# A change to a kernel

A Trainium2 kernel in Tile. Each change is traced through the code before it is run; then its result is given, and at the end why.

## The inputs

From the reference program:

~~~python
D_MODEL = 1024
BATCH = 1
SEQ = 512
DEPTH = 1
DEC_BATCH = 8
DEC_SEQ = 16
PAST_LEN = 256
CHUNK = 64
EPS = 1e-6
D_FF = 2816
RET_HEADS = 8
RET_DK = 64
RET_DV = 64
MLA_HEADS = 8
MLA_Q_LORA = 384
MLA_KV_LORA = 256
MLA_NOPE = 64
MLA_ROPE = 32
MLA_DQK = MLA_NOPE + MLA_ROPE
MLA_DV = 64
ROPE_BASE = 10000.0
Q_BLOCK = 128
SSM_HEADS = 16
SSM_HEADDIM = 64
SSM_D_INNER = SSM_HEADS * SSM_HEADDIM
SSM_GROUPS = 2
SSM_STATE = 128
CONV_W = 4
CONV_DIM = SSM_D_INNER + 2 * SSM_GROUPS * SSM_STATE
D_MIX = RET_HEADS * RET_DV + MLA_HEADS * MLA_DV + SSM_D_INNER
RET_COLS = 2 * RET_HEADS * RET_DK + 2 * RET_HEADS * RET_DV
MLA_COLS = MLA_Q_LORA + MLA_KV_LORA + MLA_ROPE
SSM_COLS = SSM_D_INNER + CONV_DIM + SSM_HEADS
IN_COLS = RET_COLS + MLA_COLS + SSM_COLS
kernel_name = 'hymba_style_retention_mla_ssd_streaming_step'
~~~

The reference program's inputs, by name, type and shape:

~~~text
x_prompt: float32 [1, 512, 1024]
x_sample: float32 [8, 16, 1024]
cache_mla_ckv: float32 [1, 8, 256, 256]
cache_mla_krope: float32 [1, 8, 256, 32]
state_ret: float32 [1, 8, 8, 64, 64]
state_ssm: float32 [1, 8, 16, 64, 128]
state_conv: float32 [1, 8, 3, 1536]
ffn1_norm: float32 [1, 1024]
ffn1_wgu: float32 [1, 1024, 5632]
ffn1_wd: float32 [1, 2816, 1024]
mix_norm: float32 [1, 1024]
w_in: float32 [1, 1024, 5296]
ret_norm: float32 [1, 8, 64]
mla_q_norm: float32 [1, 384]
mla_kv_norm: float32 [1, 256]
mla_w_uq: float32 [1, 384, 768]
mla_w_ukv: float32 [1, 256, 1024]
mla_q_gain: float32 [1, 96]
mla_k_gain: float32 [1, 96]
ssm_conv_w: float32 [1, 4, 1536]
ssm_conv_b: float32 [1, 1536]
ssm_dt_bias: float32 [1, 16]
ssm_a_log: float32 [1, 16]
ssm_d: float32 [1, 16]
ssm_norm: float32 [1, 2, 512]
w_out: float32 [1, 2048, 1024]
ffn2_norm: float32 [1, 1024]
ffn2_wgu: float32 [1, 1024, 5632]
ffn2_wd: float32 [1, 2816, 1024]
~~~

## The kernel

This version passes the check below. Parts that the changes do not touch are left out, as marked.

~~~python
import numpy as np
import concourse.bacc as bacc
import concourse.bass as bass
import concourse.tile as tile
from concourse import bass_utils, mybir
from contextlib import ExitStack, contextmanager
from concourse.masks import make_identity
F32 = mybir.dt.float32
F32R = mybir.dt.float32r
I32 = mybir.dt.int32
AF = mybir.ActivationFunctionType
ALU = mybir.AluOpType
AX = mybir.AxisListType
PSUM = bass.MemoryType.PSUM
P = 128
D = 1024
NK = 8
SEQ = 512
DB = 8
DS = 16
T = SEQ + DB * DS
NT = T // P
H2 = T // 2
DFF = 2816
NF = DFF // P
GROUPS = (4, 4, 4, 4, 4, 2)
PSLOT = (0, 1, 2, 5, 3, 6, 4)
TCKW = dict(schedule_with_timeline_sim=True)
PAST = 256
EPS = 1e-6
RH = 8
MH = 8
SH = 16
NX = 12
CQ, CKV, CR = 384, 256, 32
PREW = SEQ + 3 + DB * (DS + 3)
NEG = -1.0e30
C_U = 0
C_TRI = 256
C_BM = 512
C_RCOS = C_BM + DB
C_RSIN = C_RCOS + NT * 32
C_QSC = C_RSIN + NT * 32
C_KSC = C_QSC + 16
C_CDEC = C_KSC + 16
C_MCOS = C_CDEC + 8
C_MSIN = C_MCOS + NT * 16
C_PCOS = C_MSIN + NT * 16
C_PSIN = C_PCOS + 32
C_W = C_PSIN + 32
R_DTB, R_ALOG, R_SSMD, R_QG, R_KG, R_KVN = 0, 16, 32, 48, 80, 112
R_W = R_KVN + CKV
K_F1, K_MX, K_F2, K_QN, K_SN, K_RN, K_CW, K_CB = 0, 8, 16, 24, 27, 35, 39, 87
K_W = K_CB + NX
def constants():
# ... lines 56 to 73 left out
    lg = np.log(1.0 - 2.0 ** (-5.0 - np.arange(RH)))
    for s, (idx, n) in enumerate(((i, P), (i % DS, DS))):
        c[:, C_QSC + 8 * s:C_QSC + 8 * s + 8] = np.exp(lg[None, :] * (idx[:, None] + 1.0))
        c[:, C_KSC + 8 * s:C_KSC + 8 * s + 8] = np.exp(-lg[None, :] * (idx[:, None] + 1.0)) * 64 ** -0.5
# ... lines 78 to 89 left out
def segment_constants():
    r = np.zeros((16, 8, P), np.float32)
    for k in range(16):
        r[k, k % 8] = -1.0
    l = np.zeros((2 * NT, T), np.float32)
    for t in range(NT):
        l[2 * t:2 * t + 2, t * P:(t + 1) * P] = 1.0
    return r.reshape(16, 8 * P), l
def tm_unit(w, cols):
    s = np.concatenate([w[:, a:b] for a, b in cols], axis=1)
    return s.reshape(NK, P, -1).transpose(1, 0, 2).reshape(P, -1)
def layout(i):
    a = {}
    x = np.concatenate([i["x_prompt"].reshape(SEQ, D), i["x_sample"].reshape(DB * DS, D)], axis=0)
    a["xT"] = x.T.reshape(NK, P, T).transpose(1, 0, 2)
    for n in ("1", "2"):
        w = i[f"ffn{n}_wgu"][0].reshape(NK, P, 2, NF, P)
        w = w.transpose(3, 1, 2, 0, 4).reshape(NF, P, 4, NK // 2, P)[:, :, [0, 1, 3, 2]]
        a["wgu" + n] = w.reshape(NF, P, 2 * NK * P)
        w = i[f"ffn{n}_wd"][0].reshape(NF, P, 4, 256)
        f0 = 0
        for gi, g in enumerate(GROUPS):
            a[f"wd{n}{gi}"] = w[f0:f0 + g].transpose(2, 1, 0, 3).reshape(4, P, g * 256)
            f0 += g
# ... lines 114 to 117 left out
    full += [[(256 * u, 256 * u + 256)] for u in range(8)]
    a["wint"] = np.stack([tm_unit(w, c) for c in full])
    a["winc"] = tm_unit(w, [(mo + 256, mo + CQ), (do, do + 16), (mo + CQ + CKV, mo + CQ + CKV + CR)])
    a["winx"] = np.stack([tm_unit(w, [(xo + 256 * u, xo + 256 * u + 256)]) for u in range(6)])
    w = i["w_out"][0]
    a["wos"] = w[1024:].reshape(NK, P, 2, 4, P).transpose(3, 1, 0, 2, 4).reshape(4, P, 2048)
    a["woa"] = w[:1024].reshape(NK, P, 4, 256).transpose(2, 1, 0, 3).reshape(4, P, 2048)
    a["wuq"] = i["mla_w_uq"][0].reshape(3, P, 2, 384).transpose(2, 1, 0, 3).reshape(2, P, 1152)
    w = i["mla_w_ukv"][0].reshape(2, P, MH, 2, 64)
# ... lines 127 to 142 left out
    def col(v):
        return v.reshape(-1, P).T
# ... lines 145 to 152 left out
OUTS = {
    "yT": (P, NK, T), "ckv": (P, NT, CKV), "krope": (P, NT, CR), "retp": (P, 4, 64), "rets": (P, DB, 4, 64),
    "ssmp": (P, 1024), "ssms": (DB, P, 1024), "convo": (P, NX, 27),
}
def unlayout(o):
    y = o["yT"].transpose(2, 1, 0).reshape(T, D)
    def toks(a):
        a = a.transpose(1, 0, 2).reshape(T, -1)
        return a[:SEQ].reshape(1, 1, SEQ, -1), a[SEQ:].reshape(1, DB, DS, -1)
# ... lines 162 to 172 left out
def body(tc, a):
    nc = tc.nc
    V, S, G, PE, Q = nc.vector, nc.scalar, nc.gpsimd, nc.tensor, nc.sync
    levels = {}
    level = [None]
    def prio(n):
        if level[0] is not None:
            levels[level[0]] = tc.cur_priority
        level[0] = n
        tc.cur_priority = levels.get(n, int((n + 1) * 100000))
    @contextmanager
    def urgent():
        cur = level[0]
        prio(-1)
        yield
        prio(cur)
    def pool(stack, name, bufs=1, **kw):
        return stack.enter_context(tc.tile_pool(name=name, bufs=bufs, reuse_waits="tile", **kw))
# ... lines 191 to 194 left out
    def bcol(ap, n):
        return ap.unsqueeze(2).broadcast_to([ap.shape[0], ap.shape[1], n])
    def brow(ap, n):
        return ap.unsqueeze(1).broadcast_to([ap.shape[0], n, ap.shape[1]])
    uid = [0]
    def nm(s):
        uid[0] += 1
        return f"{s}_{uid[0]}"
    cst = core.tile([P, C_W], F32, tag="cst", name="cst")
    rowp = core.tile([P, R_W], F32, tag="rowp", name="rowp")
    colp = core.tile([P, K_W], F32, tag="colp", name="colp")
    ident = core.tile([P, P], F32, tag="ident", name="ident")
    ones = core.tile([P, P], F32, tag="ones", name="ones")
# ... lines 208 to 210 left out
    rstd = core.tile([P, NT], F32, tag="rstd", name="rstd")
    rhalf = core.tile([P, NT], F32, tag="rhalf", name="rhalf")
    R_st = ExitStack()
    R = pool(R_st, "R1", side="right").tile([P, T], F32, tag="R", name="R")
    accs = [None]
    tri = cst[:, C_TRI:C_TRI + 2 * P].rearrange("p (s t) -> p s t", s=2)
    U = cst[:, C_U:C_U + 2 * P].rearrange("p (s t) -> p s t", s=2)
    bmask = cst[:, C_BM:C_BM + DB]
    mcos = cst[:, C_MCOS:C_MCOS + NT * 16].rearrange("p (t c) -> p t c", t=NT)
    msin = cst[:, C_MSIN:C_MSIN + NT * 16].rearrange("p (t c) -> p t c", t=NT)
    x_dr = [tc.dram_tile([P, T], F32, name=f"x_dr{k}") for k in range(NK)]
    def rsqrt(out, v, shape, tag, where=None):
        core = where or base
        y = core.tile(shape, F32, tag=tag + "y", name=nm(tag + "y"))
        hv = core.tile(shape, F32, tag=tag + "h", name=nm(tag + "h"))
        t = core.tile(shape, F32, tag=tag + "t", name=nm(tag + "t"))
        V.tensor_single_scalar(y.bitcast(I32), v.bitcast(I32), 1, op=ALU.logical_shift_right)
        V.tensor_scalar(y.bitcast(I32), y.bitcast(I32), -1, -550020641, op0=ALU.mult, op1=ALU.add)
        V.tensor_scalar_mul(hv, v, 0.5)
        for k in range(3):
            V.tensor_mul(t, y, y)
            V.tensor_mul(t, t, hv)
            V.scalar_tensor_tensor(out if k == 2 else y, t, 1.5, y, op0=ALU.subtract, op1=ALU.mult)
    class Cols:
        def __init__(self, tiles, starts):
            self.tiles, self.starts = tiles, starts
        def __getitem__(self, key):
            sl = key[1]
            i = max(j for j, c in enumerate(self.starts) if c <= sl.start)
            return self.tiles[i][:, sl.start - self.starts[i]:sl.stop - self.starts[i]]
    def split(raw, w):
        hv = ring.tile([P, 1024], F32R, tag="wh", name=nm("wh"), bufs=5)[:, :w]
        lv = ring.tile([P, 1024], F32R, tag="wl", name=nm("wl"), bufs=5)[:, :w]
        S.copy(hv, raw)
        V.tensor_sub(lv, raw, hv.bitcast(F32))
        return hv, lv
    def wunit(src, n, parts=None):
        hs, ls, starts = [], [], []
        with urgent():
            for c0, c1 in parts or ((0, n // 2), (n // 2, n)):
                raw = ring.tile([P, 1024], F32, tag="wr", name=nm("wr"))[:, :c1 - c0]
                Q.dma_start(out=raw, in_=src[:, c0:c1])
                hv, lv = split(raw, c1 - c0)
                hs.append(hv)
                ls.append(lv)
                starts.append(c0)
        return Cols(hs, starts), Cols(ls, starts)
    def sunit(src, where):
        a, b = slice(0, 512), slice(512, 1024)
        def part(raw, h, l):
            S.copy(h, raw)
            V.tensor_sub(l, raw, h.bitcast(F32))
        with urgent():
            ra = ring.tile([P, 1024], F32, tag="wr", name=nm("wr"))
            Q.dma_start(out=ra, in_=src[:, 0:1024])
            rb = ring.tile([P, 1024], F32, tag="wr", name=nm("wr"))
            Q.dma_start(out=rb, in_=src[:, 1024:2048])
            h1, l1 = split(ra, 1024)
            h2 = ring.tile([P, 1024], F32R, tag="wh", name=nm("wh"), bufs=5)
            l2 = ring.tile([P, 1024], F32R, tag="wl", name=nm("wl"), bufs=5)
# ... lines 271 to 275 left out
            h3 = where.tile([P, 1024], F32R, tag="sh", name=nm("sh"))
            l3 = where.tile([P, 1024], F32R, tag="sl", name=nm("sl"))
            part(rb, h3, l3)
            V.tensor_sub(ra[:, b], ra[:, b], rb[:, a])
            h4 = where.tile([P, 512], F32R, tag="s4h", name=nm("s4h"))
            l4 = where.tile([P, 512], F32R, tag="s4l", name=nm("s4l"))
            part(ra[:, b], h4, l4)
        src_of = ((h1, l1, a), (h1, l1, b), (h4, l4, a), (h2, l2, a), (h2, l2, b), (h3, l3, a), (h3, l3, b))
        return [(h[:, c], l[:, c]) for h, l, c in src_of]
    xh, xl = [None] * NK, [None] * NK
    def slot(k, where=None):
        xh[k] = (where or xt).tile([P, T], F32R, tag=f"xh{k}", name=nm(f"xh{k}"))
        xl[k] = (where or xt).tile([P, T], F32R, tag=f"xl{k}", name=nm(f"xl{k}"))
        return xh[k], xl[k]
    def norm_in(k, src, gcol, tmp):
        if k == 0:
            accs[0] = tmp.tile([P, T], F32, tag="acc", name=nm("acc"))
        acc = accs[0]
        h, l = slot(k)
        S.activation(h, src, AF.Copy, scale=gcol)
        V.scalar_tensor_tensor(l, src, gcol, h.bitcast(F32), op0=ALU.mult, op1=ALU.subtract)
        if k == 0:
            S.activation(acc, src, AF.Square)
        else:
            sq = tmp.tile([P, T], F32, tag="sq", name=nm("sq"), bufs=2)
            S.activation(sq, src, AF.Square)
            V.tensor_add(acc, acc, sq)
    def norm_stats(bank, tmp):
        ps = bank()
        acc = accs[0]
        for t in range(NT):
            PE.matmul(ps[:, 2 * t:2 * t + 2], acc[:, t * P:(t + 1) * P], ones[:, 0:2], start=True, stop=True)
        v = core.tile([P, NT], F32, tag="nv", name=nm("nv"))
        V.tensor_scalar(v, ps[:, 0:2 * NT].rearrange("p (t c) -> p t c", c=2)[:, :, 0], 1.0 / D, EPS, op0=ALU.mult, op1=ALU.add)
        rsqrt(rstd, v, [P, NT], "rn")
        V.tensor_scalar_mul(rhalf, rstd, 0.5)
    def spread(bank, dg, R):
        V.tensor_mul(dg.rearrange("p (t c) -> p t c", t=NT), brow(ident, NT), bcol(rstd, P))
        for hf in range(2):
            pr = bank()
            PE.matmul(pr[:, :H2], ones, dg[:, hf * H2:(hf + 1) * H2], start=True, stop=True)
            S.copy(R[:, hf * H2:(hf + 1) * H2], pr[:, :H2])
    def pair_tiles(where, tag, bufs):
        return (where.tile([P, 7, H2], F32R, tag=tag + "h", name=nm(tag + "h"), bufs=bufs),
                where.tile([P, 7, H2], F32R, tag=tag + "l", name=nm(tag + "l"), bufs=bufs))
    def ffn(n, xres, gofs, first, final, bank, pair, R):
# ... lines 322 to 327 left out
        def load(*ks):
            if first:
                with urgent():
                    for k in ks:
                        Q.dma_start(out=xres[k], in_=a["xT"][:, k, :])
        X = [None] * 4
        for q in (3, 2, 1, 0):
            X[q] = [xs.tile([P, 7, H2], F32R, tag=f"xs{c}{q}", name=nm("xs" + c)) for c in "lh"][::-1]
        load(0)
        h0, l0 = [None] * 2, [None] * 2
        for i in range(2):
            with urgent():
                raw = ring.tile([P, 1024], F32, tag="wr", name=nm("wr"))
                Q.dma_start(out=raw, in_=a["wgu" + n][0][:, i * 1024:(i + 1) * 1024])
                h0[i], l0[i] = split(raw, 1024)
            load(4) if i == 0 else load(1, 5, 2, 6, 3, 7)
        if first:
            Q.dma_start(out=cst, in_=a["cst"])
            Q.dma_start(out=rowp, in_=a["rowp"].broadcast_to([P, R_W]))
        def xtile(tag, dt=F32):
            return xt.tile([P, T], dt, tag=tag, name=nm(tag))
        def part(h, l, src):
            S.copy(h, src)
            V.tensor_sub(l, src, h.bitcast(F32))
        raws, B12 = [], []
        with urgent():
            for q in range(4):
                b1, b2 = (xtile(f"xh{2 * q + j}").rearrange("p (a b) -> p a b", a=2) for j in range(2))
                S.activation(b1.rearrange("p a b -> p (a b)"), xres[q], AF.Copy, scale=colp[:, gofs + q:gofs + q + 1])
                V.tensor_scalar_mul(b2.rearrange("p a b -> p (a b)"), xres[q + 4], colp[:, gofs + q + 4:gofs + q + 5])
                h, l = X[q]
                t = xtile(f"xl{q}", F32R).rearrange("p (a b) -> p a b", a=2)
                part(h[:, 0], l[:, 0], b1[:, 0])
                part(t[:, 0], t[:, 1], b1[:, 1])
# ... lines 362 to 364 left out
        ps = [pair(), pair()]
        for q in range(4):
            h, l = X[q]
            for k in range(2):
                for gu in range(2):
                    for hf in range(2):
                        o = (4 * (k ^ gu) + q) * P
                        x = (h[:, hf + 1], l[:, hf + 1]) if k else B12[q] if hf else (h[:, 0], l[:, 0])
                        w = h0[gu][:, o:o + P], l0[gu][:, o:o + P]
                        for i, (w_, x_) in enumerate(((w[0], x[0]), (w[0], x[1]), (w[1], x[0]))):
                            PE.matmul(ps[gu][:, hf, :H2], w_, x_, start=q == 0 and k == 0 and i == 0, stop=q == 3 and k == 1 and i == 2)
        acc = xtile("xl4")
        accs[0] = acc
        with urgent():
            for q in range(4):
# ... lines 380 to 384 left out
                V.tensor_sub(b2[:, 0], b2[:, 0], b2[:, 1])
                part(h[:, 3:5], l[:, 3:5], b1)
                part(h[:, 5:7], l[:, 5:7], b2)
            for k in range(NK):
                if k == 0:
                    S.activation(acc, xres[k], AF.Square)
                else:
                    sq = xtile(f"xl{5 + k % 2}")
                    S.activation(sq, xres[k], AF.Square)
                    G.tensor_add(acc, acc, sq)
            norm_stats(bank, None)
            spread(bank, xtile("xl7"), R)
        def scaled_silu(gt, hf):
            G.tensor_mul(gt[:, hf], gt[:, hf], R3[:, hf])
            S.activation(gt[:, hf], gt[:, hf], AF.Silu)
            G.tensor_mul(gt[:, hf], gt[:, hf], R3[:, hf])
        l_st = ExitStack()
        def emit(f, ut, acts):
            if f == NF - 1:
                x_st.close()
                lp = pool(l_st, f"la{n}", side="right")
                h2, l2 = (lp.tile([P, T], F32R, tag=c, name=nm(c)) for c in ("ah", "al"))
            else:
                i = f % 8 if f < NF - 2 else 7
                h2, l2 = xtile(f"xh{i}", F32R), xtile(f"xl{i}", F32R)
            part(h2, l2, ut.rearrange("p a b -> p (a b)"))
            acts.append((h2, l2))
        def act_tile(tag, shape):
            return act.tile(shape, F32, tag=tag, name=nm(tag))
        def first_unit(acts):
            gt, ut = act_tile("gt", [P, 2, H2]), act_tile("ut", [P, 2, H2])
            V.tensor_mul(gt, ps[0][:, :, :H2], R3)
            S.activation(gt, gt, AF.Silu)
            V.tensor_mul(ut, ps[1][:, :, :H2], R3)
            V.tensor_mul(ut, ut, gt)
            emit(0, ut, acts)
        def gu_unit(f, acts):
            w = sunit(a["wgu" + n][f], tmp)
            gt, ut = act_tile("gt", [P, 2, H2]), act_tile("ut", [P, 2, H2])
            def mm(out, p, start):
                for k in range(4):
                    o = k * P
                    x = X[k]
                    for i, (w_, x_) in enumerate(((w[p][0], x[0]), (w[p][0], x[1]), (w[p][1], x[0]))):
                        PE.matmul(out, w_[:, o:o + P], x_[:, PSLOT[p]], start=start and k == 0 and i == 0, stop=k == 3 and i == 2, skip_group_check=not start)
            def snap(src):
                s = act_tile("s", [P, H2])
                S.copy(s, src)
                return s
            A, B = bank()[:, :H2], bank()[:, :H2]
            mm(A, 0, True)
            s = snap(A)
            mm(B, 1, True)
            V.tensor_add(gt[:, 0], B, s)
            scaled_silu(gt, 0)
            yield
            C = bank()[:, :H2]
            mm(A, 5, False)
            s2 = snap(A)
            mm(C, 4, True)
            mm(A, 6, False)
            s3 = snap(A)
            V.tensor_add(ut[:, 1], C, s3)
            yield
            mm(A, 3, False)
            V.tensor_mul(ut[:, 0], A, gt[:, 0])
            mm(C, 2, False)
            V.tensor_add(gt[:, 1], C, s2)
            scaled_silu(gt, 1)
            V.tensor_mul(ut[:, 1], ut[:, 1], gt[:, 1])
            emit(f, ut, acts)
        def down(gi, acts):
            g = GROUPS[gi]
            for b in range(4):
                h, l = wunit(a[f"wd{n}{gi}"][b], g * 256, ((0, g * 256),))
                for dd in range(2):
                    d = 2 * b + dd
                    pt = pair()
                    for hf in range(2):
                        c = 0
                        for j, x in enumerate(acts):
                            o = j * 256 + dd * P
                            for w_, x_ in ((h, x[0]), (h, x[1]), (l, x[0])):
                                PE.matmul(pt[:, hf, :H2], w_[:, o:o + P], x_[:, hf * H2:(hf + 1) * H2], start=c == 0, stop=c == 3 * g - 1)
                                c += 1
                    xv = xres[d].rearrange("p (a b) -> p a b", a=2)
                    V.scalar_tensor_tensor(xv, pt[:, :, :H2], 0.5, xv, op0=ALU.mult, op1=ALU.add)
                    if final and gi == len(GROUPS) - 1:
                        Q.dma_start(out=a["yT"][:, d, :], in_=xres[d])
                    yield
        def take(it, n):
            for _ in range(n):
                next(it, None)
# ... lines 478 to 480 left out
        for gi, g in enumerate(GROUPS):
            acts = []
            per = 8 // g
            for j in range(g):
                if f == 0:
                    first_unit(acts)
                else:
                    unit = gu_unit(f, acts)
                    next(unit)
                    if prev is not None:
                        take(prev, 1)
                        prev = None
                    next(unit)
                    if gi == 0:
                        prev = unit
                    else:
                        take(todo, per // 2)
                        take(unit, 1)
                        take(todo, per - per // 2)
                f += 1
            if prev is not None:
                take(prev, 1)
                prev = None
            take(todo, 8)
            todo = down(gi, acts)
        take(todo, 8)
        l_st.close()
        st.close()
    def ffn_psum(st, n):
        pp = pool(st, "pp" + n, 4, space=PSUM)
        pq = pool(st, "pq" + n, 2, space=PSUM)
        return (lambda: pp.tile([P, 512], F32, tag="p1", name=nm("bank")), lambda: pq.tile([P, 2, 512], F32, tag="pq", name=nm("pair")))
    def rope16(eng, dst, src, cs, sn, t1, t2):
        x1, x2 = src[..., 0:16], src[..., 16:32]
        eng.tensor_mul(t1, x1, cs)
        eng.tensor_mul(t2, x2, sn)
        eng.tensor_sub(t1, t1, t2)
        eng.tensor_mul(t2, x1, sn)
        eng.tensor_mul(dst[..., 16:32], x2, cs)
        eng.tensor_add(dst[..., 16:32], dst[..., 16:32], t2)
        eng.tensor_copy(dst[..., 0:16], t1)
    NC = DB * 2
    def cache_norms(bank):
        with ExitStack() as s2:
            t0 = pool(s2, "cn", side="right")
            wkh = t0.tile([P, 2, 512], F32R, tag="wkh", name="wkh")
            wkl = t0.tile([P, 2, 512], F32R, tag="wkl", name="wkl")
            S.copy(wkh, wukv[:, :, 0, :])
            V.tensor_sub(wkl, wukv[:, :, 0, :], wkh.bitcast(F32))
            krc = t0.tile([P, NC, CR], F32, tag="cnr", name="krc")
            Q.dma_start(out=krc.rearrange("p t c -> p (t c)"), in_=a["krc"])
            ssc = t0.tile([P, NC, MH], F32, tag="ssc", name="ssc")
            krs = t0.tile([P, NC], F32, tag="krs", name="krs")
            kg = t0.tile([P, NC, CR], F32, tag="kg", name="kg_c")
            t12 = t0.tile([P, 2, PAST], F32, tag="cnl", name="kt12")
# ... lines 536 to 542 left out
            for b in range(DB):
                raw = t0.tile([P, 2, PAST], F32, tag="cnr", name=nm("cnr"))
                nc.scalar.dma_start(out=raw.rearrange("p c n -> p (c n)"), in_=a["ckvT"][b])
                ch = t0.tile([P, 2, PAST], F32R, tag="cnh", name=nm("cnh"))
                cl = t0.tile([P, 2, PAST], F32, tag="cnl", name=nm("cnl")).bitcast(F32R)
                S.copy(ch, raw)
                V.tensor_sub(cl, raw, ch.bitcast(F32))
                for kt in range(2):
                    idx = 2 * b + kt
                    pt = bank()
                    c = 0
                    for cc in range(2):
                        for x_, w_ in ((ch, wkh), (cl, wkh), (ch, wkl)):
                            PE.matmul(pt, x_[:, cc, kt * P:(kt + 1) * P], w_[:, cc, :], start=c == 0, stop=c == 5)
                            c += 1
                    sq = t0.tile([P, 512], F32, tag="kg", name=nm("nsq"))
                    S.activation(sq, pt, AF.Square)
                    V.tensor_reduce(out=ssc[:, idx, :], in_=sq.rearrange("p (h d) -> p h d", h=MH), op=ALU.add, axis=AX.X)
            V.tensor_add(ssc, ssc, bcol(krs, MH))
            V.tensor_scalar(ssc, ssc, 1.0 / 96, EPS, op0=ALU.mult, op1=ALU.add)
# ... lines 563 to 566 left out
    with ExitStack() as st:
        xp = pool(st, "x1", side="right")
        bank, pair = ffn_psum(st, "1")
        xres = [xp.tile([P, T], F32, tag=f"x{k}", name=nm("x1")) for k in range(NK)]
        ffn("1", xres, K_F1, True, False, bank, pair, R)
        prio(10)
        with ExitStack() as s2:
            np_ = pool(s2, "nmix")
            for k in range(NK):
                norm_in(k, xres[k], colp[:, K_MX + k:K_MX + k + 1], np_)
                Q.dma_start(out=x_dr[k], in_=xres[k])
            norm_stats(bank, np_)
    NPRE = 3
    NMID = 7
    MIXORDER = (7, 12, 13)
    CONVLATE = ((0,), (1,), (2,), (3,), ())
    ZPRE = 0
    ZB = 2
    DECB = 6
    MRAWB = 3
    YZB = 3
    BTB = 2
    STB = 2
    XDB = 2
    XWB = 1
    PRS = 17
    STKB = 1
    SRB = 1
    HBB = 3
# ... lines 596 to 601 left out
    def score():
        return p1.tile([P, 512], F32, tag="p1", name=nm("p1"), bufs=3)
    def turn():
        return p1.tile([P, 512], F32, tag="px", name=nm("px"), bufs=2)
    def outp():
        return p1.tile([P, 512], F32, tag="po", name=nm("po"), bufs=1)
    def one():
        uid[0] += 1
        return score() if uid[0] % 2 else turn()
    def dense():
        return pd.tile([P, 512], F32, tag="pd", name=nm("pd"))
# ... lines 613 to 616 left out
    dtr = keep.tile([P, NT, SH], F32, tag="dtr", name="dtr")
    kr = keep.tile([P, NT, CR], F32, tag="kr", name="kr")
    cqs = keep.tile([P, 2, NT], F32, tag="cqs", name="cqs")
    cqr = keep.tile([P, NT], F32, tag="cqr", name="cqr")
    css = keep.tile([P, NT], F32, tag="css", name="css")
    crs = keep.tile([P, NT], F32, tag="crs", name="crs")
    qs5 = keep.tile([P, 2, NT, 8], F32, tag="qs5", name="qs5")
    z_dr = [tc.dram_tile([P, 1024], F32, name=f"z_dr{t}") for t in range(NT)]
    qk_dr = [tc.dram_tile([P, 2048], F32, name=f"qk_dr{t}") for t in range(NT)]
    xs_dr = [tc.dram_tile([P, 1024], F32, name=f"xs_dr{t}") for t in range(NT)]
    ma_dr = tc.dram_tile([P, NK, T], F32, name="ma_dr")
    MSC = (0, 384, T)
    ms_dr = [tc.dram_tile([P, NK, MSC[i + 1] - MSC[i]], F32, name=f"ms_dr{i}") for i in range(2)]
    def tok_unit(src, w, sink, bank=dense):
        h, l = wunit(src, NK * w)
        for t in range(NT):
            ps = bank()
            c = 0
            for k in range(NK):
                for x_, w_ in ((xh, h), (xl, h), (xh, l)):
                    PE.matmul(ps[:, :w], x_[k][:, t * P:(t + 1) * P], w_[:, k * w:(k + 1) * w], start=c == 0, stop=c == 23)
                    c += 1
            sink(t, ps)
    def stage():
        return stg.tile([P, 256], F32, tag="stg", name=nm("stg"))
    def junk():
        return stg.tile([P, 256], F32, tag="jnk", name=nm("jnk"), bufs=2)
# ... lines 644 to 646 left out
    wukv = kvp.tile([P, 2, 2, 512], F32, tag="wukv", name="wukv")
    ivc = kvp.tile([P, NC, MH], F32, tag="ivc", name="ivc")
    kf = kvp.tile([P, NC, CR], F32, tag="kf", name="kf")
# ... lines 650 to 652 left out
    ckvn = mp.tile([P, NT, CKV], F32, tag="ckvn", name="ckvn")
    cT = mp.tile([P, 2, T], F32, tag="cT", name="cT")
    qTs = mp.tile([64, DB, MH, DS], F32, tag="qTs", name="qTs")
    qrs = mp.tile([CR, DB, MH, DS], F32, tag="qrs", name="qrs")
    krr = mp.tile([P, NT, CR], F32, tag="krr", name="krr")
    ssr = mp.tile([P, NT], F32, tag="ssr", name="ssr")
    gcol = mp.tile([96, 3], F32, tag="gcol", name="gcol")
# ... lines 660 to 666 left out
    cqt = t0.tile([P, NT, CQ], F32, tag="cqt", name="cqt")
    def sink_a(t, ps):
        S.activation(cqt[:, t, 0:256], ps[:, :256], AF.Copy, scale=rstd[:, t:t + 1])
        S.activation(junk(), cqt[:, t, 0:256], AF.Square, accum_out=cqs[:, 0, t:t + 1])
    def sink_c(t, ps):
        S.activation(cqt[:, t, 256:384], ps[:, :128], AF.Copy, scale=rstd[:, t:t + 1])
        V.scalar_tensor_tensor(dtr[:, t, :], ps[:, 128:144], rstd[:, t:t + 1], rowp[:, R_DTB:R_DTB + 16], op0=ALU.mult, op1=ALU.add)
        V.tensor_scalar_mul(kr[:, t, :], ps[:, 144:176], rstd[:, t:t + 1])
        S.activation(junk()[:, :128], cqt[:, t, 256:384], AF.Square, accum_out=cqs[:, 1, t:t + 1])
    def sink_d(t, ps):
        S.activation(ckvn[:, t, :], ps[:, :256], AF.Copy, scale=rstd[:, t:t + 1])
        S.activation(junk(), ckvn[:, t, :], AF.Square, accum_out=css[:, t:t + 1])
    tok_unit(a["wint"][0], 256, sink_a, one)
    tok_unit(a["winc"], 176, sink_c)
    tok_unit(a["wint"][1], 256, sink_d)
    Q.dma_start(out=a["krope"], in_=kr)
    V.tensor_add(cqs[:, 0, :], cqs[:, 0, :], cqs[:, 1, :])
# ... lines 684 to 690 left out
    def silu_sink(dst, c0):
        def sink(t, ps):
            th, tl = junk(), stage()
            S.activation(th, ps[:, :256], AF.Tanh, scale=rhalf[:, t:t + 1])
            S.activation(tl, ps[:, :256], AF.Copy, scale=rhalf[:, t:t + 1])
            V.scalar_tensor_tensor(tl, th, 1.0, tl, op0=ALU.add, op1=ALU.mult)
            Q.dma_start(out=dst[t][:, c0:c0 + 256], in_=tl)
        return sink
    def ret_unit(u):
        if u < 4:
            def sink(t, ps):
                tl = stage()
                V.tensor_mul(tl.rearrange("p (h d) -> p h d", h=4), ps[:, :256].rearrange("p (h d) -> p h d", h=4),
                             bcol(qs5[:, u // 2, t, 4 * (u % 2):4 * (u % 2) + 4], 64))
                Q.dma_start(out=qk_dr[t][:, 256 * u:256 * u + 256], in_=tl)
        elif u < 6:
            def sink(t, ps):
                tl = stage()
                S.activation(tl, ps[:, :256], AF.Copy, scale=rstd[:, t:t + 1])
                Q.dma_start(out=qk_dr[t][:, 256 * u:256 * u + 256], in_=tl)
        else:
            sink = silu_sink(qk_dr, 256 * u)
        tok_unit(a["wint"][6 + u], 256, sink)
    prio(13)
    spread(one, t0.tile([P, T], F32, tag="sq", name=nm("dg")), R)
# ... lines 716 to 721 left out
    def mix_out(src, k0, n, t, tag, bank):
        pt = bank()
        for i in range(n):
            PE.transpose(pt[:, i * P:(i + 1) * P], src[:, i * P:(i + 1) * P], ident)
        mo = stg.tile([P, 4, P], F32, tag="mo", name=nm("mo"), bufs=2)
        S.copy(mo[:, :n], pt[:, :n * P].rearrange("p (f t) -> p f t", f=n))
        dst, c0 = (ms_dr[t // 3], t % 3 * P) if tag else (ma_dr, t * P)
        Q.dma_start(out=dst[:, k0:k0 + n, c0:c0 + P], in_=mo[:, :n])
    qTps = []
    with mt_st:
        t1 = t0.tile([P, NT, 16], F32, tag="t1", name="t1")
        t2 = t0.tile([P, NT, 16], F32, tag="t2", name="t2")
        kg = t0.tile([P, NT, CR], F32, tag="kg", name="kg")
        G.tensor_mul(kg, kr, kr)
        V.tensor_reduce(out=ssr, in_=kg, op=ALU.add, axis=AX.X)
        kg = t0.tile([P, NT, CR], F32, tag="kg", name="kg_b")
        G.tensor_mul(kg, kr, brow(rowp[:, R_KG:R_KG + CR], NT))
        rope16(G, krr, kg, mcos, msin, t1, t2)
        for t in range(NT):
            V.scalar_tensor_tensor(ckvn[:, t, :], ckvn[:, t, :], crs[:, t:t + 1], rowp[:, R_KVN:R_KVN + CKV], op0=ALU.mult, op1=ALU.mult)
            pt = one()
            for c in range(2):
                PE.transpose(pt[:, c * P:(c + 1) * P], ckvn[:, t, c * P:(c + 1) * P], ident)
            S.copy(cT[:, :, t * P:(t + 1) * P], pt[:, :256].rearrange("p (c t) -> p c t", c=2))
        Q.dma_start(out=a["ckv"], in_=ckvn)
        cqh = t0.tile([P, 3, T], F32R, tag="cqh", name="cqh")
        cql = t0.tile([P, 3, T], F32R, tag="cql", name="cql")
        for t in range(NT):
            cq = cqt[:, t, :]
            S.activation(cq, cq, AF.Copy, scale=cqr[:, t:t + 1])
            pt = one()
            for c in range(3):
                PE.transpose(pt[:, c * P:(c + 1) * P], cq[:, c * P:(c + 1) * P], ident)
# ... lines 755 to 759 left out
        for u in range(2):
            h, l = wunit(a["wuq"][u], 1152, ((0, 768), (768, 1152)))
            qr = t0.tile([P, NT, 4, 96], F32, tag="qr", name=nm("qr"))
            ss = t0.tile([P, NT, 4], F32, tag="ss", name=nm("ss"))
            rs = t0.tile([P, NT, 4], F32, tag="rs", name=nm("rs"))
            for t in range(NT):
                ps = one()
                c = 0
                for k in range(3):
                    for x_, w_ in ((cqh, h), (cql, h), (cqh, l)):
                        PE.matmul(ps[:, :384], x_[:, k, t * P:(t + 1) * P], w_[:, k * 384:(k + 1) * 384], start=c == 0, stop=c == 8)
                        c += 1
                S.copy(qr[:, t].rearrange("p h d -> p (h d)"), ps[:, :384])
                qsq = t0.tile([P, 4, 96], F32, tag="sqq", name=nm("qsq"), bufs=2)
                S.activation(qsq, qr[:, t], AF.Square)
                V.tensor_reduce(out=ss[:, t, :], in_=qsq, op=ALU.add, axis=AX.X)
            V.tensor_scalar_add(ss, ss, 96 * EPS)
# ... lines 777 to 780 left out
            qa = t0.tile([P, NT, 4, 16], F32, tag="qa", name=nm("qa"))
            qb = t0.tile([P, NT, 4, 16], F32, tag="qb", name=nm("qb"))
            qc = t0.tile([P, NT, 4, 16], F32, tag="qc", name=nm("qc"))
# ... lines 784 to 793 left out
            qTp = qpp.tile([96, 4, SEQ], F32, tag=f"qTp{u}", name=nm("qTp"))
            qTps.append(qTp)
            for hh in range(4):
                pt = one()
                for t in range(4):
                    PE.transpose(pt[0:96, t * P:(t + 1) * P], qr[:, t, hh, :], ident)
                S.activation(qTp[:, hh, :], pt[0:96, :], AF.Copy, scale=gcol[:, 0:1])
            pt, pt2 = one(), one()
            for hh in range(4):
                PE.transpose(pt[0:64, hh * P:(hh + 1) * P], qr[:, 4, hh, 0:64], ident)
# ... lines 804 to 809 left out
    with ExitStack() as s2:
        wk_st = ExitStack()
        wkp = pool(wk_st, "mswk")
        wukT = wkp.tile([64, MH, CKV], F32, tag="wukT", name="wukT")
        nc.scalar.dma_start(out=wukT.rearrange("p h c -> p (h c)"), in_=a["wukT"])
        qab = m0.tile([P, 2, DB, MH, DS], F32, tag="qab", name="qab")
        for c in range(2):
            for hq in range(2):
                pt = one()
                for hh in range(4):
                    PE.matmul(pt[:, hh * P:(hh + 1) * P], wukT[:, 4 * hq + hh, c * P:(c + 1) * P], qTs[:, :, 4 * hq + hh, :], start=True, stop=True)
                for hh in range(4):
                    S.copy(qab[:, c, :, 4 * hq + hh, :], pt[:, hh * P:(hh + 1) * P].rearrange("p (b t) -> p b t", b=DB))
        def expand(iv8, ps, c0):
            ix = m0.tile([P, MH, DS], F32, tag="ix", name=nm("ix"), bufs=2)
            G.tensor_copy(ix, bcol(iv8, DS))
            PE.transpose(ps[:, c0:c0 + P], ix.rearrange("p h t -> p (h t)"), ident)
        pt = one()
        for c in range(2):
            PE.matmul(pt, cT[:, c, SEQ:T], wukv[:, c, 0, :], start=c == 0, stop=c == 1)
        sq = wkp.tile([P, 512], F32, tag="nsq", name=nm("nsq"))
        S.activation(sq, pt, AF.Square)
        ssn = m0.tile([P, MH], F32, tag="ssn", name="ssn")
        ivw = m0.tile([P, MH], F32, tag="ivw", name="ivw")
# ... lines 834 to 837 left out
        ivn = m0.tile([P, P], F32, tag="ivn", name="ivn")
        krn = m0.tile([CR, P], F32, tag="krn", name="krn")
# ... lines 840 to 847 left out
        def prep(u):
            K = ub.tile([P, 16, 96], F32, tag="K", name=nm("K"))
            Vv = ub.tile([P, 4, 256], F32, tag="Vv", name=nm("Vv"), bufs=2)
            ss = ub.tile([P, 4, 4], F32, tag="kss", name=nm("kss"))
            rs = ub.tile([P, 4, 4], F32, tag="krs", name=nm("krs"))
            for t in range(4):
# ... lines 854 to 859 left out
                ksq = ub.tile([P, 4, 64], F32, tag="ksq", name=nm("ksq"), bufs=2)
# ... lines 861 to 868 left out
            KT = ub.tile([96, 4, SEQ], F32, tag="KT", name=nm("KT"), bufs=2)
# ... lines 870 to 875 left out
        def att_s(u, i, hh, g):
            N = (i + 1) * P
            if hh == 0:
                g["sm"] = ub.tile([P, 4], F32, tag="sm", name=nm("sm"), bufs=2)
            pt = score()
            PE.matmul(pt[:, 0:N], qTps[u][:, hh, i * P:(i + 1) * P], kvs[u][0][:, hh, 0:N], start=True, stop=True)
            V.memset(pt[0:64, N - 64:N], NEG)
            mx = ub.tile([P, 1], F32, tag="mx", name=nm("mx"), bufs=4)
            V.tensor_reduce(out=mx, in_=pt[:, 0:N], op=ALU.max, axis=AX.X, negate=True)
            pr = ub.tile([P, 512], F32, tag="pr", name=nm("pr"), bufs=3)
            S.activation(pr[:, 0:N], pt[:, 0:N], AF.Exp, bias=mx, accum_out=g["sm"][:, hh:hh + 1])
            g[hh] = pr
        def att_t(u, i, hh, g):
            N = (i + 1) * P
            px = turn()
            for kt in range(i + 1):
                PE.transpose(px[:, kt * P:(kt + 1) * P], g[hh][:, kt * P:(kt + 1) * P], ident)
            pT = ub.tile([P, 512], F32, tag="pT", name=nm("pT"), bufs=3)
            (S.copy if hh % 2 else V.tensor_copy)(pT[:, 0:N], px[:, 0:N])
            g[hh] = pT
        def att_o(u, i, hh, g):
            if hh == 0:
                g["po"] = outp()
            po, Vv = g["po"], kvs[u][1]
            for kt in range(i + 1):
                PE.matmul(po[:, hh * 64:(hh + 1) * 64], g[hh][:, kt * P:(kt + 1) * P], Vv[:, kt, hh * 64:(hh + 1) * 64], start=kt == 0, stop=kt == i)
            if hh == 3:
                om = ub.tile([P, 256], F32, tag="om", name=nm("om"), bufs=2)
                V.reciprocal(g["sm"], g["sm"])
                V.tensor_mul(om.rearrange("p (h d) -> p h d", h=4), po[:, 0:256].rearrange("p (h d) -> p h d", h=4), bcol(g["sm"], 64))
                mix_out(om, 4 + 2 * u, 2, i, 0, turn)
# ... lines 907 to 916 left out
    with ExitStack() as s2:
        t0 = pool(s2, "ms0")
        t1_ = pool(s2, "ms1", 2)
        pcT = t0.tile([P, 2, MH, DB, DS], F32, tag="pcT", name="pcT")
        def sample_a(b):
            c_t = t1_.tile([P, 2, 272], F32, tag="c_t", name=nm("c_t"), bufs=3)
            c_n = t1_.tile([P, 2, CKV], F32, tag="c_n", name=nm("c_n"), bufs=3)
# ... lines 924 to 930 left out
            iv = t1_.tile([P, 272], F32, tag="iv", name=nm("iv"))
            krT = t1_.tile([CR, 272], F32, tag="krT", name=nm("krT"))
# ... lines 933 to 940 left out
            sc = t1_.tile([P, 272], F32, tag="scs", name=nm("scs"))
            V.tensor_mul(sc, ps[:, :272], iv)
            mx = t1_.tile([P, 4], F32, tag="mxs", name=nm("mxs"))
            V.tensor_reduce(out=mx[:, 0:1], in_=sc, op=ALU.max, axis=AX.X, negate=True)
            pn_ = t1_.tile([P, P], F32, tag="pn", name=nm("pn"))
# ... lines 946 to 951 left out
        def sample_b(b, c_n, sc, pn_):
# ... lines 953 to 956 left out
            pT = t1_.tile([P, 384], F32, tag="pTs", name=nm("pTs"))
# ... lines 958 to 974 left out
        om = t0.tile([P, 512], F32, tag="oms", name="oms")
# ... lines 976 to 986 left out
    bc = sp.tile([P, 4, T], F32, tag="bc", name="bc")
    dt = sp.tile([P, NT, SH], F32, tag="dt", name="dt")
    E = sp.tile([P, 352], F32, tag="E", name="E")
    ac_dr = tc.dram_tile([2, SH, T], F32, name="ac_dr")
    prio(14)
    with ExitStack() as s2:
        tp = pool(s2, "dtp")
        n = [P, NT * SH]
        def nt_(s):
            return tp.tile(n, F32, tag=s, name=nm(s))
# ... lines 997 to 999 left out
        S.activation(u, ax, AF.Exp, scale=-1.0)
# ... lines 1001 to 1010 left out
        an = tp.tile([P, SH], F32, tag="an", name="an")
        S.activation(an, rowp[:, R_ALOG:R_ALOG + 16], AF.Exp)
        V.tensor_scalar_mul(an, an, -1.0)
        da = tp.tile([P, NT, SH], F32, tag="da", name="da")
        V.tensor_mul(da, dt, brow(an, NT))
        dam = tp.tile([P, DB, SH], F32, tag="dam", name="dam")
        V.tensor_mul(dam, brow(da[:, 4, :], DB), bcol(bmask, SH))
        ps = one()
# ... lines 1019 to 1024 left out
        aT = tp.tile([SH, T], F32, tag="aT", name="aT")
# ... lines 1026 to 1030 left out
        aTh = tp.tile([SH, T], F32R, tag="aTh", name="aTh")
        aTl = tp.tile([SH, T], F32R, tag="aTl", name="aTl")
# ... lines 1033 to 1039 left out
    def bank_a():
        return p2.tile([P, 512], F32, tag="pa", name=nm("pa"), bufs=3)
    def bank_b():
        return p2.tile([P, 512], F32, tag="pb", name=nm("pb"), bufs=3)
# ... lines 1044 to 1050 left out
    St = rb.tile([P, 4, P], F32, tag="St", name="St")
    G.memset(St, 0.0)
    qpad = rb.tile([P, DB * (P + DS)], F32, tag="qpad", name="qpad")
    G.memset(qpad, 0.0)
    def ret_a(blk):
        s = 1 if blk == 4 else 0
        qk = rb.tile([P, 1024], F32, tag="qk", name=nm("qk"))
        Q.dma_start(out=qk, in_=qk_dr[blk][:, 0:1024])
        vg = rb.tile([P, 1024], F32, tag="vg", name=nm("vg"), bufs=2)
# ... lines 1060 to 1064 left out
        ro = rb.tile([P, 16, 64], F32, tag="ro", name=nm("ro"), bufs=2)
        ta = rb.tile([P, 16, 32], F32, tag="ta", name=nm("ta"))
        tb = rb.tile([P, 16, 32], F32, tag="tb", name=nm("tb"))
# ... lines 1068 to 1074 left out
        kT = rb.tile([P, 4, P], F32, tag="kT", name=nm("kT"))
        qT = rb.tile([P, 4, P], F32, tag="qT", name=nm("qT"), bufs=2)
# ... lines 1077 to 1083 left out
        at = rb.tile([P, 8, P], F32, tag="at", name=nm("at"), bufs=2)
# ... lines 1085 to 1091 left out
    def ret_b(blk, rf, vg, qT, at):
# ... lines 1093 to 1116 left out
        else:
            qd = qpad.rearrange("p (b c) -> p b c", c=P + DS)[:, :, 0:DS]
            for r in range(4):
                V.tensor_copy(qd, qT[:, r, :].rearrange("p (b t) -> p b t", b=DB))
                Sb = rb.tile([P, DB, P], F32, tag="Sb", name=nm("Sb"), bufs=2)
# ... lines 1122 to 1127 left out
                vm = rb.tile([P, DB, P], F32, tag="vm", name=nm("vm"))
                G.tensor_mul(vm, brow(v[:, r * P:(r + 1) * P], DB), bcol(bmask, P))
                sc = rb.tile([P, DB, 64], F32, tag="sc", name=nm("sc"))
# ... lines 1131 to 1140 left out
        o = rb.tile([P, 512], F32, tag="o", name=nm("o"), bufs=2)
        sq = rb.tile([P, 512], F32, tag="sq", name=nm("sq"))
        S.activation(sq, po, AF.Square)
        ss = rb.tile([P, 8], F32, tag="ss", name=nm("ss"))
        rs = rb.tile([P, 8], F32, tag="rs", name=nm("rs"))
# ... lines 1146 to 1154 left out
    cw = c1.tile([P, NX * 5], F32, tag="cw", name="cw")
    scv = c1.tile([P, NX, DB, 3], F32, tag="scv", name="scv")
    cvo = c1.tile([P, NX, 27], F32, tag="cvo", name="cvo")
    V.tensor_scalar_mul(cw, colp[:, K_CW:K_CW + NX * 5], 0.5)
    nc.scalar.dma_start(out=scv.rearrange("p x b c -> p (x b c)"), in_=a["sconv"])
    def conv_unit(u):
        h, l = wunit(a["winx"][u], 2048)
        for j in range(2):
            ft = 2 * u + j
            pre = cp.tile([P, PREW], F32, tag="pre", name=nm("pre"))
# ... lines 1165 to 1182 left out
            W = PREW - 3
            ac = cp.tile([P, PREW], F32, tag="ac", name=nm("ac"))
            th = cp.tile([P, PREW], F32, tag="th", name=nm("th"), bufs=1)
# ... lines 1186 to 1191 left out
            else:
                xo = cp.tile([P, T], F32, tag="xo", name=nm("xo"), bufs=1)
# ... lines 1194 to 1197 left out
            if ft < 8:
                xc = cp.tile([P, NT, P], F32, tag="xc", name=nm("xc"), bufs=1)
# ... lines 1200 to 1234 left out
    def bank_a():
        return p3.tile([P, 512], F32, tag="pa", name=nm("pa"))
    def bank_b():
        return p3.tile([P, 512], F32, tag="pb", name=nm("pb"))
    def bank_s():
        return p3.tile([P, 512], F32, tag="ps", name=nm("ps"))
# ... lines 1241 to 1247 left out
    with ExitStack() as s2:
        sb = pool(s2, "ssdb")
        L = sb.tile([90, T], F32R, tag="L", name="L")
        Rr = sb.tile([90, 1024], F32R, tag="Rr", name="Rr")
        def big(tag, bufs=1):
            return sb.tile([P, 1024], F32, tag=tag, name=nm(tag), bufs=bufs)
        def v16(ap):
            return ap.rearrange("p (h d) -> p h d", h=SH)
        def v8(ap):
            return ap.rearrange("p (h d) -> p h d", h=8)
# ... lines 1258 to 1270 left out
        def trans_b(tile, b0):
            pt = bank_a()
            for g in range(2):
                PE.transpose(pt[:, g * P:(g + 1) * P], bc[:, g, b0:b0 + P], ident)
            S.copy(tile, pt[:, 0:256])
        def ssd_a(blk):
# ... lines 1277 to 1285 left out
            if s == 0:
                bt = sb.tile([P, 256], F32, tag="bt", name=nm("bt"), bufs=BTB)
# ... lines 1288 to 1294 left out
            stm = sb.tile([P, 256], F32, tag="stm", name=nm("stm"), bufs=STB)
            V.tensor_mul(stm.rearrange("p (g t) -> p g t", g=2), pss[:, 0:256].rearrange("p (g t) -> p g t", g=2), brow(tri[:, s, :], 2))
            decs = []
            for q in range(4):
# ... lines 1299 to 1301 left out
                dec = sb.tile([P, 4, P], F32, tag="dec", name=nm("dec"), bufs=DECB)
# ... lines 1303 to 1307 left out
        def ssd_b(blk, bt, xdt, xdw, yz, zt, decs):
            s = 1 if blk == 4 else 0
            b0 = blk * P
            for g in range(2):
                gs = slice(g * 512, (g + 1) * 512)
                if blk > 0:
# ... lines 1314 to 1319 left out
                    yi = sb.tile([P, 512], F32, tag="yi", name=nm("yi"))
# ... lines 1321 to 1333 left out
            ss = sb.tile([P, 2], F32, tag="ss", name=nm("ss"))
            rs = sb.tile([P, 2], F32, tag="rs", name=nm("rs"))
# ... lines 1336 to 1350 left out
        def ssd_c(blk, yz):
            for g in range(2):
                mix_out(yz[:, g * 512:(g + 1) * 512], 4 * g, 4, blk, 1, bank_b)
        bts = sb.tile([P, 256], F32, tag="bts", name="bts")
        yTs = sb.tile([P, 8, P], F32, tag="yTs", name="yTs")
        xw_dr = tc.dram_tile([DB, 64, 1280], F32, name="xw_dr")
        sr = [None]
        def sample_pre():
# ... lines 1359 to 1361 left out
            dws = sb.tile([P, SH], F32, tag="dws", name="dws")
# ... lines 1363 to 1365 left out
            bh = sb.tile([P, 256], F32, tag="bh", name="bh")
# ... lines 1367 to 1373 left out
        def sample_load(b):
            st = sb.tile([P, 1280], F32, tag="st", name=nm("st"), bufs=STKB)
            for o in range(2):
                Q.dma_start(out=st[64 * o:64 * o + 64], in_=xw_dr[b + o])
            sr[0] = sb.tile([P, 1280], F32R, tag="sr", name=nm("sr"), bufs=SRB)
            S.copy(sr[0], st)
        def sample_step(b):
# ... lines 1381 to 1383 left out
            for g in range(2):
                gs = slice(g * 512, (g + 1) * 512)
                hb = sb.tile([P, 512], F32, tag="hb", name=nm("hb"), bufs=HBB)
# ... lines 1387 to 1412 left out
    ssd_st.close()
    def wout(src, sink, dof):
        for u in range(4):
            h, l = wunit(src[u], 2048)
            def mm(ps, dd, hf, k):
                o = k * 256 + dd * P
                for i, (w_, x_) in enumerate(((h, xh), (h, xl), (l, xh))):
                    PE.matmul(ps[:, :H2], w_[:, o:o + P], x_[k][:, hf * H2:(hf + 1) * H2], start=k == 0 and i == 0, stop=k == NK - 1 and i == 2)
# ... lines 1421 to 1434 left out
    def mix_in(k, src, c0, c1, wp, gcol=None):
        cs = slice(c0, c1)
        h, l = xh[k][:, cs], xl[k][:, cs]
        raw = wp.tile([P, 384], F32, tag="mraw", name=nm("mraw"))[:, 0:c1 - c0]
        Q.dma_start(out=raw, in_=src)
        if gcol is None:
            S.copy(h, raw)
            V.tensor_sub(l, raw, h.bitcast(F32))
        else:
            S.activation(h, raw, AF.Copy, scale=gcol)
            V.scalar_tensor_tensor(l, raw, gcol, h.bitcast(F32), op0=ALU.mult, op1=ALU.subtract)
# ... lines 1446 to 1450 left out
    def sink_x(d, cs, ps):
        xc = wp.tile([P, H2], F32, tag="xc", name=nm("xc"))
        Q.dma_start(out=xc, in_=x_dr[d][:, cs])
        V.tensor_add(xc, ps, xc)
        Q.dma_start(out=y_dr[d][:, cs], in_=xc)
# ... lines 1456 to 1458 left out
    xres = [x2p.tile([P, T], F32, tag=f"x{k}", name=nm("x2")) for k in range(NK)]
# ... lines 1460 to 1475 left out
    with ExitStack() as st:
        bank, pair = ffn_psum(st, "2")
        xp = pool(st, "n2")
        ffn("2", xres, K_F2, False, True, bank, pair, xp.tile([P, T], F32, tag="R", name="R2"))
    x2_st.close()
    est.close()
def kernel(**inputs):
    arrays = layout({k: np.asarray(v) for k, v in inputs.items()})
    nc = bacc.Bacc("TRN2", target_bir_lowering=False, num_devices=1, dynamic_dma_scratch_size=2048)
    aps = {}
    for n, v in arrays.items():
        aps[n] = nc.dram_tensor("in_" + n, v.shape, mybir.dt.from_np(v.dtype), kind="ExternalInput").ap()
    for n, s in OUTS.items():
        aps[n] = nc.dram_tensor("out_" + n, s, F32, kind="ExternalOutput").ap()
    with tile.TileContext(nc, **TCKW) as tc:
        body(tc, aps)
    r = bass_utils.run_bass_kernel_spmd(nc, [{"in_" + n: v for n, v in arrays.items()}], core_ids=[0])
    return unlayout({n: r.results[0]["out_" + n] for n in OUTS})
~~~

## The check

Each version is built for the chip and then run in the instruction-level simulator with its race detector on. The run must end, and the outputs must be finite and agree with the reference within bounds. A version can fail by a data race, a semaphore race, a deadlock, NaN or inf, wrong values, a read of memory that it has not written, or a refusal by the build. The simulator fills memory that was never written with NaN and refuses most reads of bytes that still belong to an earlier tile. Tile gives a tile its slot at its first write; tiles of one tag take their slots in the order in which the code first writes them, while other ready work may be reordered; a deadlock over slots is found when the kernel is built.

## Change 1, to the kernel above

~~~diff
--- before.py
+++ after.py
@@ -23,7 +23,7 @@
 H2 = T // 2
 DFF = 2816
 NF = DFF // P
-GROUPS = (4, 4, 4, 4, 4, 2)
+GROUPS = (2, 4, 4, 4, 4, 4)
 PSLOT = (0, 1, 2, 5, 3, 6, 4)
 TCKW = dict(schedule_with_timeline_sim=True)
 PAST = 256
@@ -288,13 +288,16 @@
         xl[k] = (where or xt).tile([P, T], F32R, tag=f"xl{k}", name=nm(f"xl{k}"))
         return xh[k], xl[k]
     def norm_in(k, src, gcol, tmp):
-        if k == 0:
+        if accs[0] is None:
             accs[0] = tmp.tile([P, T], F32, tag="acc", name=nm("acc"))
+            first = True
+        else:
+            first = False
         acc = accs[0]
         h, l = slot(k)
         S.activation(h, src, AF.Copy, scale=gcol)
         V.scalar_tensor_tensor(l, src, gcol, h.bitcast(F32), op0=ALU.mult, op1=ALU.subtract)
-        if k == 0:
+        if first:
             S.activation(acc, src, AF.Square)
         else:
             sq = tmp.tile([P, T], F32, tag="sq", name=nm("sq"), bufs=2)
@@ -385,15 +388,17 @@
                 V.tensor_sub(b2[:, 0], b2[:, 0], b2[:, 1])
                 part(h[:, 3:5], l[:, 3:5], b1)
                 part(h[:, 5:7], l[:, 5:7], b2)
-            for k in range(NK):
-                if k == 0:
-                    S.activation(acc, xres[k], AF.Square)
-                else:
-                    sq = xtile(f"xl{5 + k % 2}")
-                    S.activation(sq, xres[k], AF.Square)
-                    G.tensor_add(acc, acc, sq)
-            norm_stats(bank, None)
-            spread(bank, xtile("xl7"), R)
+        def statistics():
+            with urgent():
+                for k in range(NK):
+                    if k == 0:
+                        S.activation(acc, xres[k], AF.Square)
+                    else:
+                        sq = xtile(f"xl{5 + k % 2}")
+                        S.activation(sq, xres[k], AF.Square)
+                        G.tensor_add(acc, acc, sq)
+                norm_stats(bank, None)
+                spread(bank, xtile("xl3"), R)
         def scaled_silu(gt, hf):
             G.tensor_mul(gt[:, hf], gt[:, hf], R3[:, hf])
             S.activation(gt[:, hf], gt[:, hf], AF.Silu)
@@ -405,7 +410,7 @@
                 lp = pool(l_st, f"la{n}", side="right")
                 h2, l2 = (lp.tile([P, T], F32R, tag=c, name=nm(c)) for c in ("ah", "al"))
             else:
-                i = f % 8 if f < NF - 2 else 7
+                i = (f - 2) % 8 if f > 1 else 6 + f
                 h2, l2 = xtile(f"xh{i}", F32R), xtile(f"xl{i}", F32R)
             part(h2, l2, ut.rearrange("p a b -> p (a b)"))
             acts.append((h2, l2))
@@ -435,6 +440,8 @@
             mm(A, 0, True)
             s = snap(A)
             mm(B, 1, True)
+            if f == 1:
+                statistics()
             V.tensor_add(gt[:, 0], B, s)
             scaled_silu(gt, 0)
             yield
@@ -482,11 +489,11 @@
             acts = []
             per = 8 // g
             for j in range(g):
-                if f == 0:
-                    first_unit(acts)
-                else:
+                if f > 0:
                     unit = gu_unit(f, acts)
                     next(unit)
+                    if f == 1:
+                        first_unit(acts)
                     if prev is not None:
                         take(prev, 1)
                         prev = None
@@ -572,7 +579,8 @@
         prio(10)
         with ExitStack() as s2:
             np_ = pool(s2, "nmix")
-            for k in range(NK):
+            accs[0] = None
+            for k in (3, 4, 5, 6, 0, 1, 2, 7):
                 norm_in(k, xres[k], colp[:, K_MX + k:K_MX + k + 1], np_)
                 Q.dma_start(out=x_dr[k], in_=xres[k])
             norm_stats(bank, np_)
@@ -627,6 +635,15 @@
     ma_dr = tc.dram_tile([P, NK, T], F32, name="ma_dr")
     MSC = (0, 384, T)
     ms_dr = [tc.dram_tile([P, NK, MSC[i + 1] - MSC[i]], F32, name=f"ms_dr{i}") for i in range(2)]
+    def tok_first(src, w, sink, bank, order):
+        h, l = wunit(src, NK * w)
+        ps = [bank() for _ in range(NT)]
+        for k in order:
+            for t in range(NT):
+                for i, (x_, w_) in enumerate(((xh, h), (xl, h), (xh, l))):
+                    PE.matmul(ps[t][:, :w], x_[k][:, t * P:(t + 1) * P], w_[:, k * w:(k + 1) * w], start=k == order[0] and i == 0, stop=k == order[-1] and i == 2)
+        for t in range(NT):
+            sink(t, ps[t])
     def tok_unit(src, w, sink, bank=dense):
         h, l = wunit(src, NK * w)
         for t in range(NT):
@@ -676,7 +693,7 @@
     def sink_d(t, ps):
         S.activation(ckvn[:, t, :], ps[:, :256], AF.Copy, scale=rstd[:, t:t + 1])
         S.activation(junk(), ckvn[:, t, :], AF.Square, accum_out=css[:, t:t + 1])
-    tok_unit(a["wint"][0], 256, sink_a, one)
+    tok_first(a["wint"][0], 256, sink_a, one, (3, 4, 5, 6, 0, 1, 2, 7))
     tok_unit(a["winc"], 176, sink_c)
     tok_unit(a["wint"][1], 256, sink_d)
     Q.dma_start(out=a["krope"], in_=kr)
~~~

### Trace

1. Hunks in order.
 - `GROUPS` becomes (2,4,4,4,4,4). It touches the `wd` layouts, `down` and `per`.
 - `norm_in` allocates `acc` when `accs[0] is None`.
 - The sum of squares, `norm_stats` and `spread` move into `statistics()`. The `dg` tag goes from `xl7` to `xl3`.
 - `emit` gets a new index for the `xh`/`xl` tags.
 - `gu_unit(1)` calls `statistics()` after `mm(B, 1, True)`.
 - `first_unit` runs after the first `next(unit)` of f=1.
 - The `norm_in` loop order is now (3,4,5,6,0,1,2,7), with `accs[0] = None` first.
 - `tok_first` is new: NT PSUM tiles, k outermost. It replaces the first `tok_unit`.

2. Groups. NF = 2816/128 = 22, and 2+4·5 = 22. `layout` and `down` both read `GROUPS`, so `wd{n}0` is [4, P, 512] and the others are 1024 wide, within the 1024-wide `wr` tile. For g=4, `per` is 2, giving 1+1 `take(todo)` per unit. Four units take eight steps, and `down` yields 4·2 = 8 times. The final DMA test `gi == len(GROUPS) - 1` still names the last group. This closes.

3. Loop of group 0. At j=0, f=0 nothing is emitted and f becomes 1. At j=1, `unit = gu_unit(1)`, then `next(unit)`, `first_unit(acts)`, `next(unit)` and `prev = unit`. After the loop, `take(prev, 1)` runs the third part, whose `emit(1, ...)` appends second. `acts` is therefore [f0, f1], matching the rows of `wd{n}0`. `prev` is reset before group 1.

4. Does R exist before its readers? Its first readers are `scaled_silu(gt, 0)` in unit 1 and `first_unit`. `statistics()` comes before `V.tensor_add(gt[:, 0], B, s)` and `scaled_silu` in the same generator stretch, and `first_unit` follows that `next(unit)`. `spread` writes both halves of R, columns 0:320 and 320:640. `rstd` is written by `norm_stats` just before it. `acc` is the closure tile from `acc = xtile("xl4")`, first written at k=0. `xres` is still unmodified, since `down(0)` is traced later. Every reader has its writer ahead of it.

5. Tags within the FFN. `xl3` held `t` for q=3. Its left-out neighbours presumably fill `B12`, and the readers are the `ps` matmuls, all traced before `statistics()`. The `sq` tiles use `xl6` (k odd) and `xl5` (k even). `emit(0)` takes `xh6`/`xl6`, after the last `sq`. `emit(1)` takes `xh7`/`xl7`. Then f=2..5 take 0..3, f=6..9 take 4..7, f=10..13 take 0..3, f=14..17 take 4..7 and f=18..20 take 0..2; f=21 goes to the `la` pool. Does any unit take a tag before the `down` that reads it has been traced? f=8 takes `xh6`, last read by `down(0)`, which is drained during group 1. f=10 takes `xh0`, read by `down(1)`, drained during group 2. f=18 takes `xh0`, read by `down(3)`, drained during group 4. No live act is overwritten.

6. PSUM in unit 1. Pool `pp` has 4 buffers. A and B are written, then the `norm_stats` bank, `pr` 0 and `pr` 1, then C. A lives on through the unit, but the `norm_stats` bank is released after `v`, each `pr` after its `S.copy`, and B after its add. The fifth tile waits on the statistics bank or B. Neither needs `pr` 1 to release the statistics bank, so the slots turn over. The two `pq` pairs stay held until `first_unit`, and `down(0)` asks for pairs only afterwards.

7. The `act` pool is the tighter question. Unit 1's `gt` is first written before `first_unit`'s `gt`, while `first_unit`'s `ut` is first written before unit 1's `ut`. With one buffer per tag this would be a cycle: `first_unit`'s `gt` waits for unit 1's `gt`, whose last use writes unit 1's `ut`, which waits for `first_unit`'s `ut`. The pool line is left out, but its count can be bounded. `act_tile` passes no `bufs`, and tag `s` holds `s2` from part two until `V.tensor_add(gt[:, 1], C, s2)` in part three. `s3` must be written and consumed by `V.tensor_add(ut[:, 1], C, s3)` before `mm(C, 2, False)` may alter C, which precedes the read of `s2`. So `s2` and `s3` coexist in the passing kernel, and the pool has at least two buffers. Two `gt` and two `ut` slots remove the cycle.

8. `norm_in`. `accs[0] = None` precedes the loop. k=3 allocates `acc` and writes Square straight into it; the other seven add into it. `norm_stats` then reads `accs[0]`. Without the reset it would reuse the FFN's tile; the reset is there. Slot 3's last user is f=13, and slots 4..7 belong to f=14..17. All eight `xh`/`xl` are filled before `tok_first` reads them.

9. `tok_first`: T = 640, NT = 5. `one()` adds 1 to `uid`, tests parity, and `score()` or `turn()` adds 1 more through `nm`. Five consecutive calls thus see the same parity. All five tiles carry one tag, either `p1` (3 slots) or `px` (2 slots), not three and two. Code order is k=3 for t=0..4, then k=4 and so on, so with three slots ps[3] is first written while ps[0] still has seven k to go.

10. Is that a deadlock? ps[3] needs the release of ps[0], which needs ps[0]'s matmuls for k=4,5,6,0,1,2,7 and `sink(0)`. None of these reads or writes ps[3] or ps[4], and each tile has its own bank. A cycle arises only if PE must issue in code order past the blocked write. The scheduler lets other ready work pass, and the passing kernel depends on that: `split` under `urgent()` places `S.copy(hv, raw)` of later weight units at the head of the priorities, where they stall for one of 5 `wh` slots. The lower-priority activations on the same engine still have to run for those slots to free. So ps[0..2] finish their k loops, `sink_a` empties them, and ps[3], ps[4] follow. With `px` the rounds are 2, 2, 1. `sink_a` needs `rstd`, `cqt`, `cqs` and a two-buffer `junk`, none tied to ps[3]. The intended overlap is partly lost, but no cycle is found.

11. Accumulation in `tok_first`. The Trainium skill's PSUM page says a `first_mm` matmul clears written-bits over the whole bank, on the 32-partition quadrants that it writes. Each ps[t] has its own bank, `start` is set only at k=3, i=0, and `stop` at k=7, i=2. Every k is visited once: 3,4,5,6,0,1,2,7. Weight slices of 256 columns stay inside the 1024-wide halves. The sums match `tok_unit` apart from rounding order.

12. Shifted `uid` parity changes later `one()` choices. `pt, pt2 = one(), one()` already falls on one tag in either case, and two slots suffice for it. Further uses in left-out lines cannot be judged.

13. Engine legality of moved work: `G.tensor_add(acc, acc, sq)` stays in SBUF, and PSUM is read only by V and S. Space: the `xl3` tile has the old size and no pool grows.

14. Weighing: the riskiest new access is the first write of ps[3] in `tok_first`, with five same-tag tiles on three or two slots. It closes because ps[0]'s remaining matmuls and `sink_a` do not depend on it and may be scheduled first. Next is the crossed `gt`/`ut` order, closed by the two live `s` tiles. The forecast is a pass, with a build-time deadlock as the main residual risk.

Verdict before the run: it passes the check (chance of passing: 77 in 100).

### Result

The version passed the check.

## Why change 1 passed

A near version read memory that it had not written, or went out of bounds:

~~~text
RuntimeError: Attempt to read data for sbuf tensor R_80 (id: 13) accessed memory that's uninitialized
~~~

From that version to this one:

~~~diff
--- before.py
+++ after.py
@@ -441,4 +441,6 @@
             s = snap(A)
             mm(B, 1, True)
+            if f == 1:
+                statistics()
             V.tensor_add(gt[:, 0], B, s)
             scaled_silu(gt, 0)
@@ -492,5 +494,4 @@
                     next(unit)
                     if f == 1:
-                        statistics()
                         first_unit(acts)
                     if prev is not None:
~~~

`R` could most easily have been read too early, because the change moves its only fill for this FFN into `statistics()`, and that into the middle of a generator. `gu_unit(1)` calls `scaled_silu(gt, 0)` before its first `yield`, and that function multiplies by `R3[:, hf]`. The definition of `R3` is left out; it is likely a view of `R`. The line that keeps this right is `if f == 1:` with `statistics()`, placed after `mm(B, 1, True)` and before `V.tensor_add(gt[:, 0], B, s)`. `spread` therefore writes both 320-column halves of `R` before the first multiply is traced, and `first_unit`, which runs after `next(unit)`, also finds `R` filled.

In the near version `statistics()` stood after `next(unit)`, just before `first_unit(acts)`. By then `scaled_silu` had already been traced. Tile follows dependencies in traced order, so a later write does not precede an earlier read. The simulator reported `sbuf tensor R_80` as uninitialized. The message does not name the reading instruction; it is likely `G.tensor_mul(gt[:, hf], gt[:, hf], R3[:, hf])`.

The rule comes from the code's generator order and from the message.

On a chip. No chip run of this version is shown, and a pass in the simulator leaves that open.

The trace in hindsight. Step 4 decided it: it placed `statistics()` before `scaled_silu(gt, 0)` "in the same generator stretch", exactly the line that the near version moved. Step 12 opens with a false claim: the five `one()` calls and five `junk()` calls raise `uid` by 15 in `tok_first` as in `tok_unit`, and the other printed changes only move `nm` calls, so the parity after it, and the later `one()` choices, do not shift. The pass settles step 10's doubt about five tiles of one tag on three or two slots, and step 7's crossed `gt`/`ut` order, as far as the build and simulator go. Step 10 leaned on a guess about how the scheduler passes a blocked write. Step 5's "presumably" rested on the left-out lines around `B12`, and step 7 bounded a left-out pool line from the two live `s` tiles.

To carry over. When a change moves the fill of a tile into or around a Python generator, list every read traced before the first `yield`, and check that the fill is traced ahead of each one.
